# A change to a kernel

A Trainium2 kernel in Tile. Each change is traced through the code before it is run; then its result is given, and at the end why.

## The inputs

From the reference program:

~~~python
D_MODEL = 1024
BATCH = 1
SEQ = 2048
DEPTH = 1
CHUNK = 64
Q_BLOCK = 128
N_HEADS = 8
D_LATENT = D_MODEL // 8
V_HEAD_DIM = 64
ATTN_WIDTH = N_HEADS * V_HEAD_DIM
IDX_HEADS = 8
IDX_DIM = 64
TOPK_MAX = 256
POOL_WINDOWS = (2, 4, 8, 16)
N_POOL_GROUPS = 4
POOL_WIDTH = D_MODEL // 2
POOL_GROUP = POOL_WIDTH // N_POOL_GROUPS
ROPE_THETA = 500000.0
ROPE_FRACTION = 4
D_FF = 11 * D_MODEL // 4
CONV_WIDTH = 3
LN_EPS = 1e-5
ALPHA = (2.0 * DEPTH) ** 0.25
BETA = (8.0 * DEPTH) ** -0.25
PROJ_SIZES = (N_HEADS * D_LATENT,
              D_LATENT,
              IDX_HEADS * IDX_DIM,
              IDX_HEADS,
              IDX_DIM,
              POOL_WIDTH,
              2 * D_MODEL)
PROJ_WIDTH = sum(PROJ_SIZES)
PROJ_SPLITS = tuple(int(v) for v in np.cumsum(PROJ_SIZES)[:-1])
kernel_name = "hybrid_sparse_pool_convffn_deepnorm"
_drawn_inputs = setup_inputs
def setup_inputs(seed: int = 0) -> dict:
    key = jax.random.key(seed)
    ks = jax.random.split(key, 18)
    def nrm(k, shape, scale):
        return jax.random.normal(k, shape, jnp.float32) * scale
    x = nrm(ks[0], (BATCH, SEQ, D_MODEL), 1.0)
    offsets = jax.random.randint(ks[1], (BATCH, 1), 0, 4096, dtype=jnp.int32)
    positions = (offsets + jnp.arange(SEQ, dtype=jnp.int32)[None, :]).astype(jnp.int32)
    return {
        "x": x,
        "positions": positions,
        "w_in": nrm(ks[2], (DEPTH, D_MODEL, PROJ_WIDTH), D_MODEL ** -0.5),
        "w_uv": nrm(ks[3], (DEPTH, N_HEADS, D_LATENT, V_HEAD_DIM), D_LATENT ** -0.5),
        "w_attn_branch": nrm(ks[4], (DEPTH, ATTN_WIDTH, D_MODEL), ATTN_WIDTH ** -0.5),
        "w_pool": nrm(ks[5], (DEPTH, N_POOL_GROUPS, POOL_GROUP, POOL_GROUP), POOL_GROUP ** -0.5),
        "pool_scale": 1.0 + nrm(ks[6], (DEPTH, POOL_WIDTH), 0.1),
        "w_pool_branch": nrm(ks[7], (DEPTH, POOL_WIDTH, D_MODEL), POOL_WIDTH ** -0.5),
        "w_out": nrm(ks[8], (DEPTH, D_MODEL, D_MODEL), BETA * D_MODEL ** -0.5),
        "ln1_g": 1.0 + nrm(ks[9], (DEPTH, D_MODEL), 0.02),
        "ln1_b": nrm(ks[10], (DEPTH, D_MODEL), 0.02),
        "conv_w": nrm(ks[11], (DEPTH, CONV_WIDTH, 2 * D_FF), CONV_WIDTH ** -0.5),
        "conv_b": nrm(ks[12], (DEPTH, 2 * D_FF), 0.01),
        "w_ffn_up": nrm(ks[13], (DEPTH, D_MODEL, 2 * D_FF), D_MODEL ** -0.5),
        "w_ffn_down": nrm(ks[14], (DEPTH, D_FF, D_MODEL), BETA * D_FF ** -0.5),
        "ln2_g": 1.0 + nrm(ks[15], (DEPTH, D_MODEL), 0.02),
        "ln2_b": nrm(ks[16], (DEPTH, D_MODEL), 0.02),
    }
def setup_inputs(seed=0):
    import zlib
    import numpy as np
    out = dict(_drawn_inputs(seed))
    spreads = {}
    factors = {'ln1_g': 2.723, 'ln1_b': 2.801, 'conv_b': 8.0, 'ln2_g': 2.865, 'ln2_b': 2.858}
    for name, (base, spread) in spreads.items():
        noise = np.random.default_rng([zlib.crc32(name.encode()), seed]).standard_normal(out[name].shape)
        drawn = base * np.exp(spread * noise) if base else spread * noise
        out[name] = __import__('jax').numpy.asarray(drawn.astype(out[name].dtype))
    for name, factor in factors.items():
        out[name] = (out[name] * factor).astype(out[name].dtype)
    return out
~~~

## The kernel

This version passes the check below. Parts that the changes do not touch are left out, as marked.

~~~python
import heapq
import math
from contextlib import ExitStack
import concourse.bass as bass
import concourse.tile as tile
from concourse import mybir
from concourse.masks import make_identity
from concourse._compat import with_exitstack
F32 = mybir.dt.float32
F32R = mybir.dt.float32r
BF16 = mybir.dt.bfloat16
F16 = mybir.dt.float16
I32 = mybir.dt.int32
AF = mybir.ActivationFunctionType
OP = mybir.AluOpType
PSUM = bass.MemoryType.PSUM
S, D = 2048, 1024
P = 128
NB = S // P
G = 512
NG = S // G
RB = G // P
DC = D // P
H, DL, VD = 8, 128, 64
IH, ID = 8, 64
TOPK = 256
PW = 512
WINDOWS = (2, 4, 8, 16)
HALO = 16
DFF = 2816
NF = DFF // P
EPS = 1e-5
ALPHA = 2.0 ** 0.25
C_Q, C_KV, C_IDX, C_POOL, C_GA, C_GB = 0, 1024, 1024, 1736, 2248, 3272
W_IDX = 712
ROT = 16
FREQS = [500000.0 ** (-i / ROT) for i in range(ROT)]
TWO_PI = (6.28125, 0.0019350051879882812, 3.019813448190689e-07, 1.0253376273028358e-11)
MAGIC = 12582912.0
PI32 = 3.1415925
NEG = -3e38
MASKED = -1e30
ULP = 0.6 * 2.0 ** -23
# ... lines 44 to 50 stand in the diff
SPC, SPN, SPG = 0, 1, 0
TLAG = 3
PB = 0
FW = ()
MS = 'vector'
GROUPS = ((0, 1), (2,), (3,))
P1AT = (2, 2)
P1N = 1
NFIRST = 1
NSTEP = 7
STEP = 2.72
PERIOD = NSTEP * STEP
# ... lines 63 to 69 stand in the diff
    for _ in gen:
        pass
class Clocks:
    def __init__(self):
        self.pe = self.dve = self.act = self.pool = 0.0
        self.work = {"dve": 0.0, "act": 0.0, "pool": 0.0}
        self.shared = False
    def backlog(self, engine):
        return getattr(self, engine) - self.pe
class Paced:
    def __init__(self, engine, which, clocks):
        self._e, self._w, self._c = engine, which, clocks
    def __getattr__(self, name):
        f = getattr(self._e, name)
        if not callable(f) or name == "dma_start":
            return f
        def call(*args, **kw):
            out = args[0] if args else kw["out"]
            n = out.free_size()
            if self._w == "pe":
                self._c.pe += 0.109 if name == "transpose" else max(0.106, 0.0134 + n / 2400.0)
            else:
                rate = {"dve": 1.04, "act": 0.84, "pool": 2.2}[self._w]
                fixed = 0.17
                if "accum_out" in kw:
                    fixed = 0.47 if self._w == "act" else 0.29
                elif self._w == "dve" and name in ("tensor_scalar", "tensor_copy"):
                    rate = 0.52
                if self._w == "pool" and name == "tensor_scalar":
                    rate = 0.95
                if name == "tensor_tensor_reduce":
                    n = args[1].free_size()
# ... lines 102 to 108 stand in the diff
                self._c.work[self._w] += cost
            return f(*args, **kw)
        return call
class PacedCore:
    def __init__(self, nc, clocks):
        self.tensor = Paced(nc.tensor, "pe", clocks)
        self.vector = Paced(nc.vector, "dve", clocks)
        self.scalar = Paced(nc.scalar, "act", clocks)
        self.gpsimd = Paced(nc.gpsimd, "pool", clocks)
        self.sync = nc.sync
class Share:
    def __init__(self, gen, steps, of):
        self.gen, self.rate, self.credit, self.done = gen, steps / of, 0.0, False
    def tick(self):
        self.credit += self.rate
        while self.credit > 0 and not self.done:
            self.credit -= 1
            self.step()
    def step(self):
        try:
            next(self.gen)
        except StopIteration:
            self.done = True
    def flush(self):
        while not self.done:
            self.step()
class Weights:
    def __init__(self, k, specs, pool=True, first=False, period=None):
        self.k, self.specs, self.pool, self.first, self.period = k, specs, pool, first, period
        self.raw, self.parts = {}, {}
        self.kept = {}
    def load(self, i):
        if i < len(self.specs) and i not in self.raw:
            if self.period and i >= self.period:
                self.raw[i] = None
                self.parts[i] = [self.reload(kept, ap.shape)
                                 for kept, ap in zip(self.kept[i % self.period], self.specs[i])]
                return
# ... lines 147 to 171 left out
    def split(self, i, pool=None):
        pool = self.pool if pool is None else pool
# ... lines 174 to 188 left out
class Kern:
    def __init__(self, ctx, tc, a, out):
        self.clocks = Clocks()
        self.tc, self.nc, self.a, self.out = tc, PacedCore(tc.nc, self.clocks), a, out
        self.stores, self.older, self.bg, self.late = [], [], [], []
        self.due, self.serial, self.open, self.tasks = [], 0, [], []
        self.const = ctx.enter_context(tc.tile_pool(name="const", bufs=1))
        self.big = ctx.enter_context(tc.tile_pool(name="big", bufs=34))
        self.mid = ctx.enter_context(tc.tile_pool(name="mid", bufs=8))
        self.sm = ctx.enter_context(tc.tile_pool(name="sm", bufs=4))
        self.front = ExitStack()
        ctx.callback(self.front.close)
        self.first = self.front.enter_context(tc.tile_pool(name="early", bufs=1))
        self.rowpool = ExitStack()
        ctx.callback(self.rowpool.close)
        self.pre = self.rowpool.enter_context(tc.tile_pool(name="pre", bufs=8))
        self.rows8 = self.spare = None
        self.dram = ctx.enter_context(tc.tile_pool(name="dram", bufs=1, space=bass.MemoryType.DRAM))
        self.p2 = ctx.enter_context(tc.tile_pool(name="p2", bufs=2, space=PSUM))
        self.banks = ExitStack()
        ctx.callback(self.banks.close)
        self.p1 = self.banks.enter_context(tc.tile_pool(name="p1", bufs=4, space=PSUM))
        self.n, self.shared = 0, True
    def _name(self, s):
        self.n += 1
        return f"{s}{self.n}"
    def T(self, shape, dt=F32):
        return self.big.tile(shape, dt, tag="s4", name=self._name("b"))
    def raw(self, shape):
        return self.T(shape)
    def M(self, shape, dt=F32):
        return self.mid.tile(shape, dt, tag="s2", name=self._name("m"))
    def C(self, shape, dt=F32, name="c"):
        n = self._name(name)
        return self.const.tile(shape, dt, tag=n, name=n)
    def sml(self, shape, dt=F32, tag="t", bufs=None):
        return self.sm.tile(shape, dt, tag=tag, name=self._name(tag), bufs=bufs)
    def PS1(self, shape=(P, 512), ahead=2):
        while len(self.open) > ahead:
            self.evict_step(self.open[0], True)
        return self.p1.tile(list(shape), F32, tag="p1", name=self._name("p1_"))
    def PS2(self, shape=(P, 1024)):
        return self.p2.tile(list(shape), F32, tag="p2", name=self._name("p2_"))
    def E(self, shape, dt=F32, name="e"):
        n = self._name(name)
        return self.first.tile(shape, dt, tag=n, name=n)
    def R(self, shape, dt=F32):
        if self.rows8 is None:
            self.rowpool.close()
# ... lines 238 to 244 stand in the diff
        self.rowpool.close()
        self.front.close()
        self.more = self.front.enter_context(self.tc.tile_pool(name="more", bufs=12, reuse_waits="tile"))
    def L(self, shape, dt=F32):
        return self.more.tile(shape, dt, tag="more", name=self._name("l"))
    def regroup(self):
        self.banks.close()
        self.p3 = self.banks.enter_context(self.tc.tile_pool(name="p3", bufs=2, space=PSUM))
    def PS3(self, shape=(P, 2, 512)):
        return self.p3.tile(list(shape), F32, tag="p3", name=self._name("p3_"))
    def DT(self, shape, dt=F32, name="d"):
        n = self._name(name)
        return self.dram.tile(shape, dt, tag=n, name=n)
    def split(self, hi, lo, src, pool=False):
        nc = self.nc
        if pool:
            m = PIECE if self.shared else src.shape[1]
            if self.shared and len(src.shape) == 3:
                k = src.shape[2]
                m = max(1, PIECE // k)
            for i in range(0, src.shape[1], m):
                c = slice(i, i + m)
                nc.gpsimd.tensor_scalar(hi[:, c], src[:, c], 1.0, 1.0, op0=OP.mult, op1=OP.mult)
                nc.gpsimd.tensor_tensor(lo[:, c], src[:, c], hi[:, c].bitcast(F32), op=OP.subtract)
        else:
            nc.scalar.activation(hi, src, AF.Copy)
            nc.vector.tensor_tensor(lo, src, hi.bitcast(F32), op=OP.subtract)
    def split_new(self, src, pool=False):
        hi, lo = self.T(list(src.shape), F32R), self.T(list(src.shape), F32R)
        self.split(hi, lo, src, pool)
        return hi, lo
    def mm3(self, ps, ah, al, bh, bl, first, last, onto=False):
        mm = self.nc.tensor.matmul
        return [mm(ps, ah, bh, start=first, stop=False, skip_group_check=onto),
                mm(ps, ah, bl, start=False, stop=False, skip_group_check=onto),
                mm(ps, al, bh, start=False, stop=last, skip_group_check=onto)]
    def store(self, dst, src):
# ... lines 282 to 293 left out
    def run_due(self, until=None):
        while self.due and self.due[0][0] <= (self.clocks.pe if until is None else until):
            heapq.heappop(self.due)[2]()
    def evict(self, *stages):
        e = list(stages)
        self.open.append(e)
        self.when(self.clocks.pe + 0.25, lambda: self.evict_step(e))
    def evict_step(self, e, all=False):
        while e:
            engine, f = e.pop(0)
            f()
            if e and not all:
                self.when(getattr(self.clocks, engine), lambda: self.evict_step(e))
                return
        self.open = [o for o in self.open if o is not e]
# ... lines 309 to 319 left out
    def spawn(self, gen, *engines):
        task = {"gen": gen, "engines": engines, "hold": 0.0}
        self.tasks.append(task)
        return task
    def next_group(self):
        if not self.tasks and self.bg and self.bg[0][0]():
            self.leader = self.spawn(self.bg.pop(0)[1], "act", "dve")
        return bool(self.tasks)
    def advance_task(self, t):
        r = next(t["gen"], "end")
        if r == "end":
            self.tasks = [o for o in self.tasks if o is not t]
        elif r == WAIT:
            return False
        elif r is not None:
            t["hold"] = r
        return True
    def background(self):
        moved = True
        while moved and self.next_group():
            moved = False
            for t in list(self.tasks):
                if t["hold"] <= self.clocks.pe and all(self.clocks.backlog(e) < SLACK for e in t["engines"]):
                    moved |= self.advance_task(t)
            self.run_due()
    def force(self, done):
        while not done() and self.next_group():
            for t in list(self.tasks):
                self.run_due(1e9)
                self.advance_task(t)
        self.run_due(1e9)
# ... lines 351 to 358 left out
    def tables(self):
# ... lines 360 to 382 left out
        for tab, shift in ((self.sin, 0.0), (self.cos, math.pi / 2)):
            r = self.M([P, n])
            nc.vector.tensor_scalar(r, ang, shift, None, op0=OP.add)
            nc.vector.tensor_scalar(kf, r, PI32, -2 * math.pi, op0=OP.is_gt, op1=OP.mult)
# ... lines 387 to 395 left out
    def setup(self):
# ... lines 397 to 410 left out
        self.d_xT = [[self.DT([P, 2, 2, G], name="xT") for _ in range(DC // 2)] for _ in range(NG)]
# ... lines 412 to 414 left out
        self.d_gm = [self.DT([P, DC, 2, G], name="gm") for _ in range(NG)]
# ... lines 416 to 418 left out
        self.d_x1T = [self.DT([P, 2, DC, G], name="x1T") for _ in range(2)]
        self.d_c = [self.DT([P, 4, 4, G], name="xc") for _ in range(2)]
        self.d_h = [[self.DT([P, 1024], name="h") for _ in range(NF)] for _ in range(2)]
        self.I = {}
# ... lines 423 to 432 left out
        for g in range(NG):
            specs += [block(C_POOL + P * k) for k in range(4)]
            specs += [cols(C_Q + 256 * c, 256) for c in range(4)]
            specs += [block(C_GA + P * j) for j in range(DC)]
            for j in range(4):
                specs += [block(C_GB + 256 * j), block(C_GB + 256 * j + P), [wpb[:, :, 256 * j:256 * j + 256]]]
        self.nab = len(specs) // NG
        self.ab = Weights(self, specs, period=self.nab)
    def load_x(self, g, pairs=range(DC // 2)):
        for c in pairs:
            t = self.T([P, 2, G])
            self.nc.sync.dma_start(t, self.a["xT"][g, c])
            self.xraw.setdefault(g, []).append(t)
    def split_ahead(self, g, n):
        for _ in range(n):
            self.early.setdefault(g, []).append(self.split_new(self.xraw[g].pop(0)))
    def split_x(self, g, use):
        if not self.early.get(g):
            self.split_ahead(g, 1)
        self.xt = self.early[g]
        for c in range(DC // 2):
            if len(self.xt) == c + 1 and self.xraw[g]:
                self.split_ahead(g, 1)
            use(c)
            for i, t in enumerate(self.xt[c]):
                self.spill.append((self.d_xT[g][c][:, i], t.bitcast(F32)))
            yield
        del self.early[g]
    def load_parts(self, g, pairs):
        for c in pairs:
            parts = self.T([P, 2, G], F32R), self.T([P, 2, G], F32R)
            for i, t in enumerate(parts):
                self.nc.sync.dma_start(t.bitcast(F32), self.d_xT[g][c][:, i])
            self.xr.setdefault(g, []).append(parts)
    def proj_t(self, ps, w, pairs=range(DC // 2)):
        (wh, wl), = w
        for dc in (2 * c + i for c in pairs for i in range(2)):
# ... lines 470 to 476 stand in the diff
        for dc in (2 * c + i for c in pairs for i in range(2)):
            xh, xl = self.xt[dc // 2]
# ... lines 479 to 485 stand in the diff
        x1, x2 = src
        o1, o2 = out
        n = 1
        for v in shape[1:]:
            n *= v
        ts = []
        for xx, tab in ((x1, cos), (x2, sin), (x2, cos), (x1, sin)):
            t = self.first.tile([P, P], F32, tag="rope", name=self._name("rope"), bufs=4)
            v = t[:, :n]
            if len(shape) == 3:
                v = v.rearrange("p (a b) -> p a b", a=shape[1])
            elif len(shape) == 4:
                v = v.rearrange("p (a b c) -> p a b c", a=shape[1], b=shape[2])
            nc.vector.tensor_tensor(v, xx, tab, op=OP.mult)
            ts.append(v)
        nc.vector.tensor_tensor(o1, ts[0], ts[1], op=OP.subtract)
        nc.vector.tensor_tensor(o2, ts[2], ts[3], op=OP.add)
    def proj_index(self, g, done):
        nc = self.nc
        if g < 2:
            rows = [self.pre.tile([P, 704], F32, tag="pre", name=self._name("pre")) for _ in range(RB)]
        else:
            rows = [self.T([P, 704]) for _ in range(RB)]
        self.rows[g] = rows
        for c in range(3):
            if g == 0:
                self.wi_parts.append(self.wi.get(c))
            w = self.wi_parts[c]
            n = 256 if c < 2 else 200
            if c == 0:
                accs = [self.PS1() for _ in range(RB)]
                def use(pair):
                    for rb in range(RB):
                        drain(self.proj_r(accs[rb][:, :256], w, rb, 256, [pair]))
                n = 0
                for _ in self.split_x(g, use):
                    if n == (XAT if g else 3) and g + 1 < NG:
# ... lines 523 to 529 left out
            for rb in range(RB):
# ... lines 531 to 537 left out
                b = g * RB + rb
# ... lines 539 to 553 left out
    def finish_index(self, g):
        nc = self.nc
        rows = self.rows.pop(g)
        krs, kds = self.M([P, RB, DL]), self.M([P, RB, 2, ID])
        for rb in range(RB):
            b = g * RB + rb
# ... lines 560 to 575 left out
    def keys(self, g, krs, kds):
# ... lines 577 to 579 left out
        for rb in range(RB):
# ... lines 581 to 591 left out
    def proj_q(self, g):
        nc = self.nc
        base = g * self.nab + 4
        bs = slice(g * RB, (g + 1) * RB)
        for c in range(4):
            w = self.ab.get(base + c)
            rows = self.T([P, RB, 256])
            def rotate(c=c, rows=rows):
                v = rows.rearrange("p b (h d) -> p b h d", d=DL)
                cs, sn = (t[:, bs, None, :].to_broadcast([P, RB, 2, ROT]) for t in (self.cos, self.sin))
                halves = (v[:, :, :, 0:16], v[:, :, :, 16:32])
                self.rope(halves, halves, cs, sn, [P, RB, 2, ROT])
                self.qpend.append((g, c, rows))
            for rb in range(RB):
                ps = self.PS1()
                yield from self.proj_r(ps[:, :256], w, rb, 256)
                self.evict(("act", lambda rb=rb, ps=ps, rows=rows:
                            nc.scalar.activation(rows[:, rb], ps[:, :256], AF.Copy)),
                           *([("dve", rotate)] if rb + 1 == RB else []))
# ... lines 611 to 615 left out
    def store_q(self):
        g, c, rows = self.qpend.pop(0)
        for i in range(2):
            ps = self.PS1()
            for rb in range(RB):
# ... lines 621 to 626 left out
    def proj_pool(self, g):
# ... lines 628 to 630 left out
        for k in range(4):
            if k == 0:
# ... lines 633 to 635 left out
                for pair in range(DC // 2):
# ... lines 637 to 651 left out
    def window(self, g, k, u, win):
        nc = self.nc
        st = {"cur": u, "s": 1}
# ... lines 655 to 657 left out
        def add():
            cur, s = st["cur"], st["s"]
# ... lines 660 to 662 left out
            st["cur"], st["s"] = nxt, 2 * s
        def last():
            add() if k else first()
            self.when(self.clocks.pool, less)
        def less():
            cur = st["cur"]
            p = st["p"] = self.M([P, G])
            nc.vector.scalar_tensor_tensor(p, cur[:, HALO:], 1.0 / win, u[:, HALO:], op0=OP.mult, op1=OP.subtract)
            if g == 0:
                t = self.sml([P, HALO], tag="head")
                nc.gpsimd.tensor_tensor(t[:, :win], cur[:, HALO:HALO + win], self.rcount[:, :win], op=OP.mult)
                nc.gpsimd.tensor_tensor(p[:, :win], t[:, :win], u[:, HALO:HALO + win], op=OP.subtract)
            self.when(max(self.clocks.dve, self.clocks.pool if g == 0 else 0), high)
        def high():
            t = st["t"] = self.T([P, 2, G], F32R)
            nc.scalar.activation(t[:, 0], st["p"], AF.Copy)
            self.when(self.clocks.act, low)
        def low():
            t = self.pooled[k] = st["t"]
            nc.vector.tensor_tensor(t[:, 1], st["p"], t[:, 0].bitcast(F32), op=OP.subtract)
        return [first] * (k > 0) + [add] * (k - 1) + [last]
# ... lines 684 to 700 left out
    def proj_gates(self, g):
# ... lines 702 to 722 left out
        base += DC
        for j in range(4):
# ... lines 725 to 744 left out
            if j == 3 and g + 1 < NG:
                self.load_parts(g + 1, range(NPRE, DC // 2))
# ... lines 747 to 762 left out
                    self.scores_to(2 * i + 2)
                yield 2.6
    def index_scores(self, g):
        nc = self.nc
        blocks = [b for b in range(g * RB, (g + 1) * RB) if b >= 2]
        rows, doubled, parts = {}, {}, {}
        def load(b):
            rows[b] = self.M([P, IH * ID])
            nc.sync.dma_start(rows[b], self.d_qi[b])
        def double(b):
            qd = doubled[b] = self.T([P, IH, 2, ID])
            nc.vector.tensor_copy(qd, rows.pop(b).rearrange("p (h d) -> p h d", d=ID)[:, :, None, :]
                                  .to_broadcast([P, IH, 2, ID]))
        def prepare(b):
            qd = doubled.pop(b)
            ps = self.PS2([P, IH, P])
            for h in range(IH):
                nc.tensor.transpose(ps[:, h], qd[:, h].rearrange("p a d -> p (a d)"), self.ident)
            def high():
                hi = parts[b] = [self.T(list(ps.shape), F32R)]
                nc.scalar.activation(hi[0], ps, AF.Copy)
                self.when(self.clocks.act, low)
            def low():
                lo = self.T(list(ps.shape), F32R)
                nc.vector.tensor_tensor(lo, ps, parts[b][0].bitcast(F32), op=OP.subtract)
                parts[b].append(lo)
                st["used"] -= 1
                st["parts"] = self.clocks.dve
            st["used"] += 1
            self.when(self.clocks.pe + 0.25, high)
        def piece(row, wsc, h, lo, hi):
            nch = 1 if hi - lo <= 512 else 2
            cw = (hi - lo) // nch
            ps = self.PS2([P, 2, 512])
            for c in range(nch):
                ks = slice(lo + c * cw, lo + c * cw + cw)
                nc.tensor.matmul(ps[:, c, :cw], qh[:, h], self.kst[:, ks], start=True, stop=False)
                nc.tensor.matmul(ps[:, c, :cw], ql[:, h], self.kst[:, ks], start=False, stop=True)
# ... lines 801 to 809 stand in the diff
                    nc.vector.scalar_tensor_tensor(row[:, lo:hi], rl, wsc, row[:, lo:hi], op0=OP.mult, op1=OP.add)
                st["left"] -= 1
            st["used"] += 1
            st["left"] += 1
            self.when(self.clocks.pe + 0.25, relu)
        st = {"used": 0, "left": 0, "parts": 0.0}
        load(blocks[0])
        yield self.clocks.pe + 10.0
        double(blocks[0])
        yield self.clocks.dve
        prepare(blocks[0])
        for b in blocks:
            N = P * (b + 1)
            more = b + 1 in blocks
            if more:
                load(b + 1)
            while len(parts.get(b, ())) < 2:
                yield WAIT
            yield st["parts"]
            qh, ql = parts.pop(b)
            spans = [(0, N)] if N <= 1024 else [(0, N // 2), (N // 2, N)]
            row = self.place(b)
            for h in range(IH):
                if h == HD and more:
                    double(b + 1)
                if h == HP and more:
                    while st["used"] > 1:
                        yield WAIT
                    prepare(b + 1)
                wsc = self.ws[:, b, h:h + 1]
                for lo, hi in spans:
                    while st["used"] > 1:
                        yield WAIT
                    piece(row, wsc, h, lo, hi)
                    yield
            while st["left"]:
                yield WAIT
            getattr(nc, MS).memset(row[0:64, N - 64:N], NEG)
    def place(self, b):
        if b < 8:
            if b % 2 == 0:
                self.shared_row = self.R([P, 2048])
            t = self.shared_row[:, b % 2 * 1024:(b % 2 + 1) * 1024]
        else:
            t = self.R([P, 2048])
        self.I[b] = t[:, :P * (b + 1)]
        return self.I[b]
    def select(self, blocks):
        nc = self.nc
        sets = [blocks[:len(blocks) // 2]] + [[b] for b in blocks[len(blocks) // 2:]]
        F, pend, junk = [], [None] * len(sets), [self.T([P, 2048], BF16) for _ in range(2)]
        for half in sets:
            f = self.sml([P, 4], I32, tag="F", bufs=10)[:, :len(half)]
            nc.gpsimd.memset(f, 0)
            F.append(f)
        def count(k, i, c):
            x = self.I[sets[k][i]]
            f = F[k].bitcast(F32)[:, i:i + 1]
            out = junk[k > 0][:, :x.shape[1]]
            if k:
                nc.scalar.activation(out, x, AF.Sign, bias=f, scale=-1.0, accum_out=c[:, i:i + 1])
            else:
                nc.vector.tensor_scalar(out, x, f, None, op0=OP.is_ge, op1=OP.add, accum_out=c[:, i:i + 1])
        def decide(k, bit, f2=None):
            c, n = pend[k], len(sets[k])
            h = self.sml([P, 4], I32, tag="h")[:, :n]
            if f2 is None:
                f2 = self.sml([P, 4], I32, tag="F", bufs=10)[:, :n]
            width = P * (sets[k][0] + 1)
            lim, op = (width - 2.0 * TOPK + 1.0, OP.is_gt) if k else (TOPK - 0.5, OP.is_lt)
            nc.vector.tensor_scalar(h, c, lim, -1.0 if bit == 31 else float(2 ** bit), op0=op, op1=OP.mult)
            if bit == 31:
                nc.vector.tensor_scalar(f2, h, 0x40000000, None, op0=OP.bitwise_xor)
            else:
                nc.vector.scalar_tensor_tensor(f2, h, 2 ** (bit - 1) if bit else 0, F[k],
# ... lines 885 to 893 stand in the diff
                    while ready[k] is None:
                        yield WAIT
                    yield ready[k]
                    pend[k] = self.sml([P, 1], tag="ca", bufs=8)
                    count(k, 0, pend[k])
                    ready[k] = None
                    self.when(self.clocks.act, lambda k=k, bit=bit: settle(k, bit))
                    yield
        last = self.sml([P, 4], I32, tag="F", bufs=10)
        self.spawn(signs(), "act")
        self.leader["engines"] = "dve",
        for bit in range(31, -1, -1):
            cd = self.sml([P, 4], tag="cd")[:, :len(sets[0])]
            for i in range(len(sets[0])):
                count(0, i, cd)
                yield
            pend[0] = cd
            decide(0, bit)
        while len(self.tasks) > 1 or None in ready:
            yield WAIT
        self.leader["engines"] = "act", "dve"
        sets, F = [sets[0], [b for half in sets[1:] for b in half]], [F[0], last[:, :len(sets) - 1]]
        for k, half in enumerate(sets):
            f, nh = F[k].bitcast(F32), len(half)
            cg = self.sml([P, 4], tag="cg")[:, :nh]
            for i, b in enumerate(half):
                n = P * (b + 1)
                nc.vector.tensor_scalar(junk[0][:, :n], self.I[b][:, :n], f[:, i:i + 1], None, op0=OP.is_gt, op1=OP.add,
                                        accum_out=cg[:, i:i + 1])
                yield
            fx, ab = (self.sml([P, 4], tag=x)[:, :nh] for x in ("fx", "ab"))
            t0, tn, st = (self.sml([P, 4], tag=x)[:, :nh] for x in ("t0", "tn", "st"))
            nc.vector.tensor_scalar(fx, cg, TOPK - 0.5, None, op0=OP.is_gt)
            nc.vector.scalar_tensor_tensor(ab, f, -1.0, f, op0=OP.mult, op1=OP.max)
            nc.vector.scalar_tensor_tensor(st, ab, ULP, fx, op0=OP.mult, op1=OP.mult)
            nc.vector.tensor_tensor(t0, f, st, op=OP.add)
            nc.vector.scalar_tensor_tensor(ab, t0, -1.0, t0, op0=OP.mult, op1=OP.max)
# ... lines 931 to 933 left out
            yield self.clocks.dve
            signed = []
            def sign(i):
                N = P * (half[i] + 1)
                sg = self.T([P, N], F16)
                nc.scalar.activation(sg, self.I[half[i]], AF.Sign, bias=tn[:, i:i + 1])
                signed.append((sg, self.clocks.act))
            sign(0)
            for i, b in enumerate(half):
                N = P * (b + 1)
                if i + 1 < nh:
                    sign(i + 1)
# ... lines 946 to 951 left out
                nd = self.sml([P, 1], tag="nd")
                nc.vector.scalar_tensor_tensor(nd, cu[:, N - 1:N], fx[:, i:i + 1], cg[:, i:i + 1],
                                               op0=OP.mult, op1=OP.subtract)
                nc.vector.tensor_scalar(nd, nd, float(TOPK), None, op0=OP.add)
                nc.vector.tensor_scalar(eq, cu, nd, None, op0=OP.is_gt)
# ... lines 957 to 980 left out
        (a, b), (c, d) = self.split_new(k0), self.split_new(v0)
        self.uvh, self.uvl = self.split_new(w, pool=True)
        (e, f), (g, h) = self.split_new(k1, pool=True), self.split_new(v1, pool=True)
        self.kh, self.kl, self.vh, self.vl = [a, e], [b, f], [c, g], [d, h]
    def load_q(self, b):
        nc = self.nc
        g, rb = divmod(b, RB)
        q = self.T([P, H, P])
        nc.sync.dma_start(q, self.d_q[g][:, :, rb * P:(rb + 1) * P])
        m = self.T([P, P * (b + 1)], BF16)
        if b < 2:
            nc.gpsimd.memset(m, 0.0)
            nc.gpsimd.memset(m[0:64, P * (b + 1) - 64:], MASKED)
        else:
            self.force(lambda: self.selected >= b)
            self.settle()
            nc.sync.dma_start(m, self.d_msk[b])
        self.qraw[b] = (q, m)
    def split_q(self, b):
        q, m = self.qraw.pop(b)
        self.qs[b] = self.split_new(q, pool=b > 0) + (m,)
    def scores(self, b, hf):
        nc = self.nc
        if hf == 0:
            if b == 0:
                self.split_q(0)
            if b + 1 < NB:
                self.load_q(b + 1)
        elif b + 1 < NB:
            self.split_q(b + 1)
        qh, ql, m = self.qs[b]
        if hf == 1:
            del self.qs[b]
        N = P * (b + 1)
        npc = (N + 1023) // 1024
        st = self.unit[(b, hf)] = {"p": [], "sum": self.sml([P, 4, 2], tag="ssum", bufs=10), "np": npc}
        cost = 12.0 * N * 0.00042
# ... lines 1018 to 1024 stand in the diff
                ps = self.PS2()
                for c in range(0, n, 512):
# ... lines 1027 to 1033 stand in the diff
                if pc < npc - 1:
                    yield 1.0 / (4 * npc)
            if npc == 2:
                nc.vector.tensor_scalar(mx[:, 0:1], mx[:, 0:1], mx[:, 1:2], -SCALE, op0=OP.max, op1=OP.mult)
            else:
                nc.vector.tensor_scalar(mx[:, 0:1], mx[:, 0:1], -SCALE, None, op0=OP.mult)
            for pc, (s, n) in enumerate(ps_):
                nc.scalar.activation(s, s, AF.Exp, bias=mx[:, 0:1], scale=SCALE, accum_out=st["sum"][:, h4, pc:pc + 1])
            st["p"].append([s for s, _ in ps_])
            yield 1.0 / (4 * npc)
        r = self.sml([P, 4], tag="rinv", bufs=10)
        if npc == 2:
            nc.vector.tensor_tensor(r, st["sum"][:, :, 0], st["sum"][:, :, 1], op=OP.add)
            nc.vector.reciprocal(r, r)
        else:
            nc.vector.reciprocal(r, st["sum"][:, :, 0])
        st["r"] = r
    def values(self, b, hf):
        nc = self.nc
        st = self.unit.pop((b, hf))
        acc = []
        def av(kb, pt):
            if kb == 0:
                acc.append(self.PS1())
            self.mm3(acc[0], self.vh[kb // 8][:, kb % 8], self.vl[kb // 8][:, kb % 8], pt[:, 0], pt[:, 1],
                     kb == 0, kb == b)
            if kb == b:
                i = b % 2
                if i == 0:
                    self.pair[hf] = (self.T([P, 4, 2, P], F32R), self.T([P, 4, 2, P], F32R), [])
                oh, ol, rs = self.pair[hf]
                rs.append(st["r"])
                o = self.T([P, 4, P])
                nc.scalar.activation(o.rearrange("p h q -> p (h q)"), acc[0], AF.Copy)
                self.split(oh[:, :, i], ol[:, :, i], o, pool=PB <= b < NB - 1)
                if i == 1:
                    r = self.M([P, 2, 4, VD])
                    for n, v in enumerate(rs):
                        nc.gpsimd.tensor_copy(r[:, n], v.unsqueeze(2).to_broadcast([P, 4, VD]))
                    self.tails.append([TLAG, lambda: tail(oh, ol, r)])
        def tail(oh, ol, r):
# ... lines 1075 to 1087 left out
            g, rb = divmod(b - 1, RB)
            self.store(self.d_at[g][:, 2 * hf:2 * hf + 2, rb * P:(rb + 2) * P], at.rearrange("p j i q -> p j (i q)"))
        for kb in range(b + 1):
            ps = self.PS1([P, 4, P])
            for h4 in range(4):
                p = st["p"][h4][kb // 8]
# ... lines 1094 to 1129 left out
    def scores_to(self, target):
        while not self.sdone and self.spos < target - 1e-6:
            step = next(self.schain, None)
            if step is None:
# ... lines 1134 to 1156 left out
    def moments(self, y):
        nc = self.nc
        st = self.sml([P, 2, nc.vector.BN_STATS_DIM], tag="bn")
        for i in range(2):
            nc.vector.bn_stats(st[:, i], y[:, i * 512:(i + 1) * 512])
        mv = self.sml([P, nc.vector.BN_AGGR_DIM], tag="mv")
        nc.vector.bn_aggr(mv, st)
        return mv
    def layer_norm(self, y, gb):
        nc = self.nc
        mv = self.moments(y)
        v, r, t = (self.sml([P, 1], tag=x) for x in ("lv", "lr", "lt"))
# ... lines 1169 to 1183 left out
    def mix_load_half(self, n, pool):
        c, kk = divmod(n, DC // 2)
# ... lines 1186 to 1191 left out
    def transpose_x1(self, b, y):
        ps = self.PS3([P, DC, P]) if self.p3 else self.PS2([P, DC, P])
        for dc in range(DC):
            self.nc.tensor.transpose(ps[:, dc], y[:, dc * P:(dc + 1) * P], self.ident)
        t = (self.T if b // RB + 1 == NG else self.L)([P, DC, P])
        self.nc.scalar.activation(t, ps, AF.Copy)
        rb = b % RB
        self.nc.scalar.dma_start(self.d_x1T[b // 8][:, b // RB % 2, :, rb * P:(rb + 1) * P], t)
# ... lines 1200 to 1215 left out
    def mix_out(self):
# ... lines 1217 to 1223 left out
        def load_gm(n):
            if n < NG * DC:
                gm = [self.M([P, G]) for _ in range(2)]
                for i, t in enumerate(gm):
                    nc.sync.dma_start(t, self.d_gm[n // DC][:, n % DC, i])
# ... lines 1229 to 1233 left out
        for g in range(NG):
            at = [self.split_new(t) for t in nxt]
            mixed = []
            for dc in range(DC):
                load_gm(g * DC + dc + 2)
                gm = gms.pop(0)
                ps = self.PS1()
                cs = slice(dc * P, (dc + 1) * P)
# ... lines 1242 to 1251 left out
                if g == 0:
                    self.wo.append(self.mix_load_half(dc, dc % 2 == 1))
# ... lines 1254 to 1257 left out
            for rb in range(RB):
                y = self.T([P, D])
                b = g * RB + rb
# ... lines 1261 to 1263 left out
            if g + 1 < NG:
                nxt = load_at(g + 1)
                order = [(rb, c) for rb in range(RB) for c in range(2)]
                if g == 2:
                    beside = Share(self.combine_x(0), 8, 8)
            else:
                order = [(rb, c) for c in range(2) for rb in range(RB)]
                beside = Share(self.ffn_ahead(), 8, 8)
                self.plan_up()
            for rb, c in order:
# ... lines 1274 to 1276 left out
                for dc in range(DC):
                    wh, wl = self.wo[c * 4 + dc // 2]
                    self.mm3(ps, mixed[dc][:, 0, r], mixed[dc][:, 1, r], wh[:, dc % 2], wl[:, dc % 2],
                             dc == 0, dc == DC - 1)
                nc.vector.scalar_tensor_tensor(ys[rb][:, cs], ys[rb][:, cs], ALPHA, ps, op0=OP.mult, op1=OP.add)
                if c:
                    b = g * RB + rb
                    self.layer_norm(ys[rb], gb)
                    self.after(5 if rb > 1 and g + 1 == NG else 3 if rb + 1 < RB else 4, lambda b=b, y=ys[rb]: self.transpose_x1(b, y))
# ... lines 1286 to 1351 left out
    def norm_stages(self, y, gb, act, dst):
        nc = self.nc
        mu, v, r, t = (self.sml([P, 1], tag=x, bufs=6) for x in ("nm", "nv", "nr", "nt"))
        if act:
            s, q = (self.sml([P, 1], tag=x) for x in ("ls", "lq"))
# ... lines 1357 to 1379 left out
        at = self.at
# ... lines 1381 to 1500 left out
    def halos(self):
        nc, hl, he, cw = self.nc, self.hl, self.he, self.cw
        t = self.sml([P, 2 * NF], tag="he", bufs=1)
# ... lines 1504 to 1536 left out
    def down(self):
# ... lines 1538 to 1544 left out
        def out_rows(g, rb):
            b = g * RB + rb
            return self.out[0, b * P:(b + 1) * P, :]
        def product(i, rb, c, first, last):
            (wh, wl), h = self.dparts[i]
            r, cs = slice(rb * P, (rb + 1) * P), slice(c * 512, (c + 1) * 512)
            self.mm3(acc[rb][:, c], h[:, 0, r], h[:, 1, r], wh[:, cs], wl[:, cs], first, last)
        def load_rows(g):
            ys = []
            for rb in range(RB):
                y = self.T([P, D])
                nc.sync.dma_start(y, self.d_x1[g * RB + rb])
# ... lines 1557 to 1564 left out
        for g in range(NG):
            acc = [self.PS2([P, 2, 512]) for _ in range(2)] + [self.PS3([P, 2, 512]) for _ in range(2)]
            last = LASTF if g + 1 == NG else 0
            head = 2 if g == 0 else 0
            for f in range(NF - last):
# ... lines 1570 to 1581 left out
                else:
                    for rb in range(RB):
                        for c in range(2):
                            product(i, rb, c, f == 0, f == NF - 1)
                if f == NF - 3 - last:
# ... lines 1587 to 1590 left out
            if not last:
                for rb in range(RB):
                    finish(g, rb, True)
        for f in range(NF - last, NF):
# ... lines 1595 to 1598 left out
        for rb in range(RB - 1):
            for f in range(NF - last, NF):
# ... lines 1601 to 1607 left out
        y, ps = ys[RB - 1], acc[RB - 1]
        st = self.sml([P, 2, nc.vector.BN_STATS_DIM], tag="bn")
        cs = [slice(c * 512, (c + 1) * 512) for c in range(2)]
        for c in range(2):
            for f in range(NF - last, NF):
                product(g * NF + f, RB - 1, c, False, f == NF - 1)
            add(y[:, cs[c]], ps[:, c])
            nc.vector.bn_stats(st[:, c], y[:, cs[c]])
        mv = self.sml([P, nc.vector.BN_AGGR_DIM], tag="mv")
        nc.vector.bn_aggr(mv, st)
        v, r, t = (self.sml([P, 1], tag=x) for x in ("lv", "lr", "lt"))
# ... lines 1619 to 1625 left out
        for c in cs:
            nc.vector.scalar_tensor_tensor(y[:, c], y[:, c], r, gb[1][:, c], op0=OP.mult, op1=OP.add)
            nc.sync.dma_start(out_rows(g, RB - 1)[:, c], y[:, c])
    def scores_and_selection(self, groups):
        for g in groups:
            yield from self.index_scores(g)
        blocks = [b for g in groups for b in range(g * RB, (g + 1) * RB) if b >= 2]
        yield from self.select(blocks)
    def run(self):
# ... lines 1635 to 1641 left out
        self.posi = self.M([NB, P], I32)
# ... lines 1643 to 1649 left out
        self.load_x(0, range(2, DC // 2))
# ... lines 1651 to 1653 left out
        for groups in GROUPS:
            self.bg.append((lambda g=groups[-1]: self.keyed >= g, self.scores_and_selection(groups)))
# ... lines 1656 to 1661 left out
        self.load_parts(0, range(NFIRST, DC // 2))
        with self.tc.manual_schedule():
            for g in range(NG):
                self.clocks.shared = g == 0
# ... lines 1666 to 1685 left out
def kernel(**inputs):
# ... lines 1687 to 1692 left out
    ins["xT"] = np.ascontiguousarray(
        ins["x"][0].reshape(NG, G, DC // 2, 2, P).transpose(0, 2, 4, 3, 1))
# ... lines 1695 to 1702 left out
~~~

## The check

Each version is built for the chip and then run in the instruction-level simulator with its race detector on. The run must end, and the outputs must be finite and agree with the reference within bounds. A version can fail by a data race, a semaphore race, a deadlock, NaN or inf, wrong values, a read of memory that it has not written, or a refusal by the build. The simulator fills memory that was never written with NaN and refuses most reads of bytes that still belong to an earlier tile. Tile gives a tile its slot at its first write; tiles of one tag take their slots in the order in which the code first writes them, while other ready work may be reordered; a deadlock over slots is found when the kernel is built.

## Change 1, to the kernel above

~~~diff
--- before.py
+++ after.py
@@ -44,7 +44,7 @@
 SCALE = DL ** -0.5
 LAG = 3
 LEAD = 2.5
-SLACK = 2.0
+SLACK = 3.0
 NPRE = 2
 HD, HP = 2, 4
 XAT = 0
@@ -63,7 +63,6 @@
 LASTF = 6
 FINE = "fine"
 WAIT = "wait"
-GRAIN = 1
 SCAN = 2.2
 PIECE = 256
 def drain(gen):
@@ -102,7 +101,7 @@
                 if name == "tensor_tensor_scan":
                     rate = SCAN
                 if self._w == "dve" and self._c.shared and "accum_out" not in kw:
-                    rate, fixed = 1.6 * rate, fixed + 0.25
+                    rate, fixed = 1.1 * rate, fixed + 0.05
                 now = max(getattr(self._c, self._w), self._c.pe)
                 cost = fixed + n * rate / 1000
                 setattr(self._c, self._w, now + cost)
@@ -238,7 +237,6 @@
             self.rows8 = self.rowpool.enter_context(self.tc.tile_pool(name="rows8", bufs=4, reuse_waits="tile"))
         return self.rows8.tile(shape, dt, tag="rows", name=self._name("i"))
     def end_selection(self):
-        self.force(lambda: not (self.tasks or self.bg))
         self.rowpool.close()
         self.spare = self.rowpool.enter_context(self.tc.tile_pool(name="spare", bufs=8, reuse_waits="tile"))
     def reuse(self):
@@ -470,7 +468,7 @@
             xh, xl = self.xt[dc // 2]
             i = dc % 2
             self.mm3(ps, wh[:, dc], wl[:, dc], xh[:, i], xl[:, i], dc == 0, dc == DC - 1)
-            if i and dc + 1 < DC and (dc // 2) % GRAIN == GRAIN - 1:
+            if dc + 1 < DC:
                 yield FINE
     def proj_r(self, ps, w, rb, n, pairs=range(DC // 2)):
         r = slice(rb * P, (rb + 1) * P)
@@ -479,7 +477,7 @@
             wh, wl = w[dc // 4]
             i, j = dc % 2, dc % 4
             self.mm3(ps, xh[:, i, r], xl[:, i, r], wh[:, j, :n], wl[:, j, :n], dc == 0, dc == DC - 1)
-            if i and dc + 1 < DC and (dc // 2) % GRAIN == GRAIN - 1:
+            if dc + 1 < DC:
                 yield FINE
     def rope(self, out, src, cos, sin, shape):
         nc = self.nc
@@ -801,9 +799,9 @@
             def relu():
                 rl = self.T([P, nch, cw])
                 nc.scalar.activation(rl, ps[:, :nch, :cw], AF.Relu, scale=ID ** -0.5)
-                st["used"] -= 1
                 self.when(self.clocks.act, lambda: add(rl.rearrange("p c w -> p (c w)")))
             def add(rl):
+                st["used"] -= 1
                 if h == 0:
                     nc.vector.tensor_scalar(row[:, lo:hi], rl, wsc, None, op0=OP.mult)
                 else:
@@ -885,9 +883,29 @@
                                                op0=OP.bitwise_xor, op1=OP.bitwise_xor)
             F[k] = f2
         ready = [0.0] * len(sets)
+        sign, quiet = {}, blocks[0] >= 2 * RB
+        def decide_apart(k, bit, f2):
+            c, lim = pend[k], P * (sets[k][0] + 1) - 2.0 * TOPK + 1.0
+            if f2 is None:
+                f2 = self.sml([P, 1], I32, tag="F", bufs=10)
+            r, d = self.sml([P, 1], tag="r", bufs=2), self.sml([P, 1], I32, tag="d", bufs=2)
+            nc.gpsimd.tensor_scalar(r, c, lim, -float(2 ** bit), op0=OP.is_gt, op1=OP.mult)
+            nc.gpsimd.tensor_scalar(d, r, float(2 ** bit // 2), sign[k], op0=OP.add, op1=OP.mult)
+            nc.gpsimd.tensor_tensor(f2, F[k], d, op=OP.add)
+            F[k] = f2
         def settle(k, bit):
-            decide(k, bit, last[:, k - 1:k] if bit == 0 else None)
+            f2 = last[:, k - 1:k] if bit == 0 else None
+            if quiet and bit < 31:
+                decide_apart(k, bit, f2)
+                ready[k] = self.clocks.pool
+                return
+            decide(k, bit, f2)
             ready[k] = self.clocks.dve
+            if quiet:
+                c, lim = pend[k], P * (sets[k][0] + 1) - 2.0 * TOPK + 1.0
+                sign[k] = self.sml([P, 1], tag="sign", bufs=2)
+                nc.gpsimd.tensor_scalar(sign[k], c, lim, -2.0, op0=OP.is_gt, op1=OP.mult)
+                nc.gpsimd.tensor_scalar(sign[k], sign[k], 1.0, None, op0=OP.add)
         def signs():
             for bit in range(31, -1, -1):
                 for k in range(1, len(sets)):
@@ -1018,7 +1036,7 @@
         for h4 in range(4):
             h = hf * 4 + h4
             ps_, mx = [], self.sml([P, 2], tag="mx")
-            if npc == 2 and self.spare is None:
+            if npc == 2 and self.spare is None and not (self.tasks or self.bg):
                 self.end_selection()
             for pc in range(npc):
                 n = min(1024, N - pc * 1024)
@@ -1027,7 +1045,10 @@
                     cw = min(512, n - c)
                     self.mm3(ps[:, c:c + cw], qh[:, h], ql[:, h], self.kh[pc][:, c:c + cw], self.kl[pc][:, c:c + cw],
                              True, True)
-                s = self.spare.tile([P, n], F32, tag="spare", name=self._name("b")) if pc else self.T([P, n])
+                if pc and self.spare:
+                    s = self.spare.tile([P, n], F32, tag="spare", name=self._name("b"))
+                else:
+                    s = self.T([P, n])
                 nc.vector.tensor_tensor_reduce(s, ps[:, :n], m[:, pc * 1024:pc * 1024 + n], scale=1.0, scalar=-3e38,
                                                op0=OP.add, op1=OP.max, accum_out=mx[:, pc:pc + 1])
                 ps_.append((s, n))
~~~

### Trace

1. Hunks in order.
- `SLACK` 2.0→3.0: pacing of background tasks.
- `GRAIN` removed.
- Shared-port pacing 1.6→1.1 and 0.25→0.05: host model only.
- `end_selection` loses its `force`: touches when `rowpool` (tag "rows") closes.
- `proj_t`/`proj_r` yield after every `dc`.
- `relu`/`add`: `st["used"] -= 1` moves to `add`; touches tag "p2" pacing.
- `select`: `sign`, `quiet`, `decide_apart`, a new `settle`; tags "F", "r", "d", "sign", all [P,1] in `sm`.
- `scores`: `end_selection` is called only when no task or `bg` entry remains; the second piece falls back to `self.T`, tag "s4", 34 slots.

2. Pacing and `GRAIN`. `Clocks` decides when closures are emitted, so these numbers reorder emission but add no accesses. Both printed uses of `GRAIN` are replaced, so the shown text leaves no dangling name. With `GRAIN = 1`, `x % 1 == 0` was always true, so the old yields fell after odd `dc` (1, 3, 5); the new ones fall after 0 to 6. The matmul order within an accumulator is unchanged: `dc == 0` starts and `dc == DC - 1` stops. `drain(self.proj_r(..., [pair]))` empties the generator whatever its yield count. The consumer of `FINE` in `run` is left out.

3. Could an interleaving at the finer yield break an open PSUM group? Each `PS1` tile is its own pool tile, [P,512] fp32 = 2 KiB, one bank. The Trainium skill's PSUM page says a start flag clears the bits of its own bank and quadrants only. Another group in another bank leaves this one alone. Nothing breaks.

4. `used`. It is raised in `piece`, now lowered in `add` rather than `relu`. Two pieces may be pending; the third meets `while st["used"] > 1: yield WAIT`. `add` is queued by `self.when(self.clocks.act, ...)`, and `background` and `force` both call `run_due`, so the counter falls. At the block end `while st["left"]` already waited for every `add`. Each `piece` increments once and each `add` decrements once; `prepare`/`low` remain paired. The rule is only stricter, and `run_due` still runs every queued `add`, so no endless wait is created.

5. `decide_apart` arithmetic. The old form at `bit` is F ^ h ^ 2^(bit-1), with h = 2^bit if c > lim.
- Bit 31 still goes through `decide`: true gives 0xFFFFFFFF ^ 0x40000000 = 0xBFFFFFFF, false gives 0x40000000. `sign` = -2·true + 1, so -1 for the negative branch and +1 otherwise.
- Bit 30, positive: F has bit 30 set and 29 clear. XOR gives F - 2^30·true + 2^29. New: d = (-2^30·true + 2^29)·1. Equal.
- Bit 30, negative: bit 30 clear, 29 set. XOR gives F + 2^30·true - 2^29. New: d = -(−2^30·true + 2^29). Equal.
- Middle, bit 15: same pattern; the trial bit is set (or clear if negative) and the lower ones are clear (or all set), so no carry arises.
- Bit 0: `2 ** 0 // 2` is 0, so d = -true·sign; old: F ^ true. Equal.

6. Is it exact in hardware? `r` and `d` hold 0 or powers of two up to 2^30, exact in fp32 and in int32. The last add is int32 + int32 → int32 through `nc.gpsimd.tensor_tensor`. The skill's GPSIMD page says an add whose inputs and output are all one 32-bit integer dtype is exact and wrapping there; F is I32 from `memset` and `decide`, `d` is I32, and `last` is I32. Here it does not round.

7. Operand legality. `sign[k]` is an fp32 [P,1] pointer scalar next to an immediate, the mix that `mx[:, 1:2], -SCALE` also uses on the vector engine. All operands are SBUF `sm` tiles; none is PSUM. `c` is `pend[k]`, written by the ACT `accum_out` before `settle` is queued. Consecutive gpsimd instructions depend on each other per partition, and Tile adds the semaphores.

8. The name `sign`. Later in `select` stands `def sign(i):`, which rebinds the same cell that `settle` and `decide_apart` read. Could a `settle` run after it? Before that line comes `while len(self.tasks) > 1 or None in ready: yield WAIT`; `ready[k]` is `None` until `settle` sets it, and `settle` reads `sign[k]` within the same call. Every settle is finished, and `sign(0)` then reaches the function. Harmless.

9. Slots of the new tags. `quiet` needs `blocks[0] >= 8`: the group with blocks 8–11 gives sets [8,9],[10],[11], so k = 1, 2 and two `sign` tiles against `bufs=2`. The next group replaces them after their bit-0 reads. "r" and "d" die within a call. "F": live are F[0..2], their successors and `last`, which takes its slot at bit 0; about 7 against 10. Could signs finish 10 bits ahead of the DVE and strand `last`? By the pacing constants the DVE spends about 3.5 µs a bit on blocks 8, 9 and ACT about 3.4; 4.5 against 4.3 on 12–15. The lead is a few bits, and allocation comes from a free pool anyway.

10. `end_selection`. The removed `force` guaranteed that no generator still read `self.I` rows when `rowpool` closed. The caller now tests `not (self.tasks or self.bg)`, the same condition. Masks for attention are still awaited: `load_q` forces `self.selected >= b`. `spare` may stay `None`; then `if pc and self.spare` selects `self.T`, so there is no `None.tile`. Mid-unit switches are safe because `ps_` stores the tile itself.

11. Capacity of "s4". While group 3 is unfinished at b ≥ 8, each unit takes 8 big tiles instead of 4, and selection's `junk` pair, or `rl`/`qh`/`ql`, sits there too. Fixed: kh, kl, vh, vl = 8, uvh, uvl = 2, q sets about 6, score units 8 to 16, pairs 4. That approaches 34 and could pass it if `force` at `load_q(12)` emits a large rest of group 3 while units are held. How far `scores_to` leads is in lines left out, so the live total cannot be formed. The larger `SLACK` and the pool-side decisions push selection to finish earlier, which shortens the window.

12. Weighing. Arithmetic, ordering, names and small slots all close. The riskiest new access is the second score piece in `self.T`; the line that bounds it is `not (self.tasks or self.bg)` opening `spare`. If anything fails it would be a slot deadlock at build, but the printed lines do not show it. A pass is forecast.

Verdict before the run: it passes the check (chance of passing: 62 in 100).

### Result

The version deadlocked.

~~~text
DeadlockException: Deadlock detected!
Tile p1_3808_15954 (needed by I-15955, InstMatmult from kernel.py::109) is waiting for a slot of tag 'p1' of pool 'p1' (bufs=4); all of that tag's slots are held by p1_3793_15888, p1_3797_15902, p1_3799_15913, p1_3803_15933.
Tile b3798_15907 (needed by I-15908, InstActivation from kernel.py::109) is waiting for a slot of tag 's4' of pool 'big' (bufs=34); all of that tag's slots are held by b2820_12182, b2821_12183, b2822_12186, b2823_12187, b2824_12190, b2825_12191, b2826_12200, b2827_12201, b2828_12210, b2829_12211, b3590_15050, b3648_15291, b3649_15292, b3705_15536, b3712_15553, b3720_15577, b3724_15594, b3731_15629, b3735_15646, b3738_15662, b3739_15663, b3746_15688, b3750_15705, b3755_15729, b3761_15757, b3765_15776, b3766_15777, b3770_15789, b3776_15817, b3781_15841, b3786_15865, b3787_15866, b3790_15875, b37 [cut]
Tile p2_3812_15976 (needed by I-15977, InstMatmult from kernel.py::109) is waiting for a slot of tag 'p2' of pool 'p2' (bufs=2); all of that tag's slots are held by p2_3801_15924, p2_3806_15945.
If the tiles on a line above must be live at the same time, raise bufs= for their tag or give some of them another tag.
  line 1720, in kernel: with tile.TileContext(nc) as tc:
~~~

## Trying a fix

Step 11 found it: second pieces in `self.T` overfill `s4`. `b3798_15907` waits on 34 `b` holders (list cut); `p1_3808_15954` and `p2_3812_15976` wait on four and two. Selection must finish before the first two-piece unit, so `spare` holds those pieces; more slots have no proven room.

~~~diff
--- before.py
+++ after.py
@@ -1037,5 +1037,6 @@
             h = hf * 4 + h4
             ps_, mx = [], self.sml([P, 2], tag="mx")
-            if npc == 2 and self.spare is None and not (self.tasks or self.bg):
+            if npc == 2 and self.spare is None:
+                self.force(lambda: not (self.tasks or self.bg))
                 self.end_selection()
             for pc in range(npc):
@@ -1046,8 +1047,5 @@
                     self.mm3(ps[:, c:c + cw], qh[:, h], ql[:, h], self.kh[pc][:, c:c + cw], self.kl[pc][:, c:c + cw],
                              True, True)
-                if pc and self.spare:
-                    s = self.spare.tile([P, n], F32, tag="spare", name=self._name("b"))
-                else:
-                    s = self.T([P, n])
+                s = self.spare.tile([P, n], F32, tag="spare", name=self._name("b")) if pc else self.T([P, n])
                 nc.vector.tensor_tensor_reduce(s, ps[:, :n], m[:, pc * 1024:pc * 1024 + n], scale=1.0, scalar=-3e38,
                                                op0=OP.add, op1=OP.max, accum_out=mx[:, pc:pc + 1])
~~~

Each unit again takes four `s4` tiles, and its second pieces use the eight `spare` slots, opened only after selection ends, as in the passing kernel. The pool-side decisions, finer yields and pacing stay. They still shift emission, so the remaining selection forced at block 8 may meet another slot limit, and the `decide_apart` tiles have not yet shown a complete run. A pass is the more likely outcome. Chance of passing: 77 in 100.

The patched version passed the check.

The run confirms that the deadlock is gone, though the patched version was not run on a chip. The patch cures it but gives up the change's overlap of selection with attention from block 8 on. That "Selection must finish" is not shown by any run: at block 8 a second piece has 128 columns, so a unit's four could share one tile, which no run tried. With `force` back in front of `end_selection`, `spare` is open before any second piece, so the fallback could no longer be reached, and removing it changes nothing more.

## Why change 1 failed

The rule that decides is the one over slots: a tile waits for its first write while all slots of its tag are held, and if the releases stand behind that wait, the build finds a deadlock. `bufs=34` of "s4" sets the limit. Lines of `values` and `scores_to` that order the releases are left out, so that the releases stood behind the wait is read from the message; the patch leaves the `bufs` of "p1" and "p2" as they are, and all three waits are gone.

Before the change, `self.force(lambda: not (self.tasks or self.bg))` emptied selection before `spare` opened, so second score pieces had eight slots of their own and never met selection tiles in "s4".

On a chip. The build stops while the instructions are being ordered, so no program exists and nothing reaches a chip.

The trace in hindsight. Step 11 reached the right place but closed it wrongly. Its own figures, 8 + 2 + 6 + (8 to 16) + 4, make 28 to 36, so the upper end already exceeds 34 before `junk`, `rl` or the other tiles that `values` takes. It wrote "approaches 34 and could pass it", then leaned on the claim that larger `SLACK` "shortens the window", which no line establishes: pacing does not bound live tiles.

Step 10 called the new test "the same condition". The expression is the same, and it keeps the closing of the row pool safe, but the effect is not: `force` made the condition true, whereas the guard only tests it and goes on without `spare`.

Step 12 named the right access, and a slot deadlock as the failure to expect. The line that it trusted to bound the count sets no limit under 34 while tasks remain, so its forecast of a pass had no bound behind it.

To carry over. When a change sends tiles from their own pool into a shared tag, or replaces a call that forces work to finish with a test that skips, add up the most tiles of that tag alive together. A sum above `bufs` only makes a tile wait; it is a deadlock where every release that could free a slot stands behind that wait, so check the order of the releases rather than trusting the pacing.
